# A change to a kernel

A Trainium2 kernel in raw Bass. Each change is traced through the code before it is run; then its result is given, and at the end why.

## The inputs

From the reference program:

~~~python
D_MODEL = 1024
BATCH = 1
SEQ = 2048
DEPTH = 1
D_MIX = 2 * D_MODEL
S5_WIDTH = D_MIX // 4
S5_GROUP = 16
S5_GROUPS = S5_WIDTH // S5_GROUP
S5_STATE = 64
S5_DT_MIN = 1e-3
S5_DT_MAX = 1e-1
SSD_HEADDIM = 64
SSD_WIDTH = 3 * D_MIX // 8
SSD_HEADS = SSD_WIDTH // SSD_HEADDIM
SSD_GROUPS = 2
SSD_STATE = 128
SSD_CONV = 4
SSD_CHUNK = 128
SSD_XBC = SSD_WIDTH + 2 * SSD_GROUPS * SSD_STATE
MLSTM_WIDTH = D_MIX - S5_WIDTH - SSD_WIDTH
MLSTM_HEADS = 6
MLSTM_VDIM = MLSTM_WIDTH // MLSTM_HEADS
MLSTM_QKDIM = MLSTM_VDIM // 2
MLSTM_QK = MLSTM_HEADS * MLSTM_QKDIM
MLSTM_CONV = 4
MLSTM_CHUNK = 64
D_FF = ((8 * D_MODEL // 3 + 255) // 256) * 256
NORM_EPS = 1e-6
IN_SPLIT_SIZES = (S5_WIDTH, SSD_WIDTH, SSD_XBC, SSD_HEADS, 2 * MLSTM_QK, MLSTM_WIDTH,
                  MLSTM_HEADS, MLSTM_HEADS, MLSTM_WIDTH)
D_IN = sum(IN_SPLIT_SIZES)
kernel_name = "hybrid_s5_ssd_mlstm_parallel_heads"
~~~

The reference program's inputs, by name, type and shape:

~~~text
x: float32 [1, 2048, 1024]
norm_pre_mix: float32 [1, 1024]
w_in: float32 [1, 1024, 4888]
s5_lambda_re: float32 [1, 32, 64]
s5_lambda_im: float32 [1, 32, 64]
s5_log_step: float32 [1, 32]
s5_b_re: float32 [1, 32, 64, 16]
s5_b_im: float32 [1, 32, 64, 16]
s5_c_re: float32 [1, 32, 16, 64]
s5_c_im: float32 [1, 32, 16, 64]
s5_d: float32 [1, 32, 16]
s5_w_glu: float32 [1, 512, 512]
s5_b_glu: float32 [1, 512]
ssd_conv_w: float32 [1, 4, 1280]
ssd_conv_b: float32 [1, 1280]
ssd_dt_bias: float32 [1, 12]
ssd_a_log: float32 [1, 12]
ssd_d: float32 [1, 12]
ssd_norm: float32 [1, 768]
mlstm_conv_w: float32 [1, 4, 768]
mlstm_conv_b: float32 [1, 768]
mlstm_b_i: float32 [1, 6]
mlstm_b_f: float32 [1, 6]
w_out: float32 [1, 2048, 1024]
norm_post_mix: float32 [1, 1024]
norm_pre_ffn: float32 [1, 1024]
w_gate: float32 [1, 1024, 2816]
w_up: float32 [1, 1024, 2816]
w_down: float32 [1, 2816, 1024]
norm_post_ffn: float32 [1, 1024]
~~~

## The kernel

This version passes the check below. Parts that the changes do not touch are left out, as marked.

~~~python
import math
from contextlib import ExitStack
import concourse.bass as bass
import numpy as np
from concourse import mybir
F32 = mybir.dt.float32
F32R = mybir.dt.float32r
ALU = mybir.AluOpType
ACT = mybir.ActivationFunctionType
ds = bass.ds
P = 128
T, D = 2048, 1024
KD = D // P
TT = T // P
NB = 512
# ... lines 16 to 19 left out
XW, HS, HD, NG, NS = 768, 12, 64, 2, 128
VW, HM, DK, DV = 768, 6, 64, 128
# ... lines 22 to 24 left out
UT, CT, CTT = 4, 16, 12
# ... lines 26 to 36 left out
    def sb(name, shape, dt=F32):
        return ctx.enter_context(nc.sbuf_tensor(name, shape, dt))
# ... lines 39 to 44 left out
def step(eng, ins, sem, value):
    ins.then_inc(sem, 1)
    eng.wait_ge(sem, value)
# ... lines 48 to 51 left out
class Chain:
    def __init__(self, eng, sem):
        self.eng, self.sem, self.base, self.k = eng, sem, 0, 0
# ... lines 55 to 60 left out
    def __call__(self, ins):
        self.k += 1
        step(self.eng, ins, self.sem, self.base + self.k)
# ... lines 64 to 72 left out
def phase_channels(nc, x_t, gain_pre, w_chan, conv_w, conv_b, ident, lam_re, lam_im, log_step, b_re, b_im, c_re, c_im, skip,
# ... lines 74 to 81 left out
    with ExitStack() as ctx:
        sb, ps, sem = scope(nc, ctx)
# ... lines 84 to 115 left out
        const_in, set_ok, act_chain, dve_chain = (sem("c_" + s) for s in ("const_in", "set_ok", "act_chain", "dve_chain"))
# ... lines 117 to 132 left out
        def _(sp):
# ... lines 134 to 141 left out
            def send_record(e, at, part, sent, made):
                sp.wait_ge(made, e + 1)
                width = part.shape[-1]
                sp.dma_start(rec_dram[2 * e:2 * e + 2, :, at:at + width].rearrange("q p m -> p q m"), part).then_inc(sent, 16)
# ... lines 146 to 183 left out
            def send_tok(c):
                m, q = divmod(c, BLK)
                if m < CTT:
# ... lines 187 to 220 left out
            for b in range(2):
                sp.wait_ge(tok_sent[b], 16 * CTT * BLK // 2)
        @block.scalar
        def _(act):
# ... lines 225 to 283 left out
            act.wait_ge(set_ok, 1)
# ... lines 285 to 317 left out
        def _(dve):
# ... lines 319 to 334 left out
            def taps(c):
                m, s = c // BLK, c % RING
                dve.wait_ge(evac_ok, BLK * FIRST + c + 1)
                if c >= RING:
                    if m - 1 < CTT:
# ... lines 340 to 350 left out
            def token_major(c):
                if c // BLK < CTT:
# ... lines 353 to 419 left out
            def rotations():
# ... lines 421 to 427 left out
                for part in (lo_t, hi_t):
                    chain(nc.vector.memset(part[:, :, 0, 0:1], 1.0))
                    chain(nc.vector.memset(part[:, :, 1, 0:1], 0.0))
                    for n in (1, 2, 4, 8):
                        c, s = (a.unsqueeze(2).to_broadcast([P, Q, n]) for a in now)
                        t = tmp.rearrange("p q n -> p (q n)")[:, 0:Q * n].rearrange("p (q n) -> p q n", q=Q)
                        product(part[:, :, 0, n:2 * n], part[:, :, 1, n:2 * n], c, s, part[:, :, 0, 0:n], part[:, :, 1, 0:n], t)
# ... lines 435 to 487 left out
            nc.vector.memset(ones[:], 1.0).then_inc(set_ok, 1)
# ... lines 489 to 516 left out
        def _(pe):
# ... lines 518 to 552 left out
            def transposes(c):
                if c // BLK < CTT:
# ... lines 555 to 558 left out
                        last = nc.tensor.transpose(tr_banks[:, c % 2, a * P:(a + 1) * P],
                                                   conv[:, c % RING, a * P:(a + 1) * P], ident_sb[:])
                    last.then_inc(tr_ok, 1)
            def setup(c):
                e, s = divmod(c, 8)
                if s == 2:
                    pe.wait_ge(w_ok, e + 1)
                    if e >= 1:
                        pe.wait_ge(wt_ok, e)
                        pe.wait_ge(kern_ok, e)
                    for q in range(2):
                        for r, w in enumerate((w_re, w_im)):
                            last = nc.tensor.transpose(wt_bank[:, (2 * q + r) * P:(2 * q + r + 1) * P],
                                                       w[:, q].rearrange("p h j -> p (h j)"), ident_sb[:])
                    last.then_inc(wt_tr, 1)
                elif s == 5:
                    pe.wait_ge(ca_ok, e + 1)
                    pe.wait_ge(wt_ok, e + 1)
                    for g in range(2):
                        lanes = slice(g * S5P, (g + 1) * S5P)
                        for q in range(2):
                            for r, b_in in enumerate((bbr, bbi)):
                                last = nc.tensor.matmul(k_banks[g][:, q, :],
                                                        b_in[lanes, 2 * e + q, :], ca[lanes, q, r, 0:J * S5H],
                                                        start=r == 0, stop=r == 1)
                    last.then_inc(k_mm, 1)
            pe.wait_ge(set_ok, 1)
            sums(0)
            pe.wait_ge(wlo_ok, 1)
            for q in range(BLK):
                first_products(q)
                if q + 1 < BLK:
                    sums(q + 1)
                products(1, q)
            pe.wait_ge(const_in, 64)
            for n in range(2, TILES):
                for q in range(BLK):
                    products(n, q)
                    c = BLK * (n - FIRST) + q
                    if c >= 2:
                        transposes(c - 2)
                    if c >= 0:
                        setup(c)
ROWS = 64
FR, IR = 32, 64
NBC = HS + HM
B_T, C_T, K_T, Q_T = (0, 1), (2, 6), 3, 7
X_C, B_C, K_C = 0, XW, XW + NG * NS + NS
HG = HS // NG
GW = HG * HD
HP = HM // 2
DA = DV + 1
NT = (XW + VW) // P
LOADS = 4
MH = 3
MASKED = (12, 15, 0, 3, 6, 9)
KM = DMIX // P
WG, WM = 4, 2
GK = XW // P
UNITS_T = 9
GROUPS_T = 5
SLOTS = BLK * UNITS_T * 4
def mixer_memory(nc):
    with ExitStack() as ctx:
        def sb(name, shape, dt=F32):
            return ctx.enter_context(nc.sbuf_tensor("m_" + name, shape, dt))
        tok_cols = sb("tok_cols", [P, TT, 4, ROWS])
        bc0, ch0, tk0, zo0 = sb("bc0", [P, NBC, P]), sb("ch0", [P, CT - CH0, P]), sb("tk0", [P, CTT * P]), sb("zo0", [P, XW + VW])
        ident_sb, mask, skip, gain = sb("ident", [P, P]), sb("mask", [P, P]), sb("skip", [P, HS]), sb("gain", [P, GK])
        decay, decay_m = sb("decay", [P, HS, TT]), sb("decay_m", [P, HP, TT])
        c_state = sb("c", [P, HP, DA])
        sb("pad_a", [P, 640])
        bc1, ch1 = sb("bc1", [P, NBC, P]), sb("ch1", [P, CT - CH0, P])
        c_old, den, stat = sb("c_old", [P, HP, DA]), sb("den", [P, 3, 2, HP]), sb("stat", [P, 4, NG])
# ... lines 633 to 649 stand in the diff
    w_raw = gate_rows[:, 0:WM * NB].rearrange("p (k m) -> p k m", k=WM)
    va = gate_rows[:, WM * NB:WM * NB + HM * DA].rearrange("p (h v) -> p h v", h=HM), va1
    AHEAD, AHEAD_MASK, AHEAD_EXP, AHEAD_W = 112, 124, 132, 116
    (expo_ok, mask_ok, xde_ok, xskip_ok, ve_ok, offs_ok) = (
        sem("m_" + n) for n in ("expo_ok", "mask_ok", "xde_ok", "xskip_ok", "ve_ok", "offs_ok"))
    (qk_mm, cb_mm, off_mm, diag_mm, state_mm, inter_mm, pv_mm, c_mm, tr_ok, acc_mm) = (
        sem("m_" + n) for n in ("qk_mm", "cb_mm", "off_mm", "diag_mm", "state_mm", "inter_mm", "pv_mm", "c_mm", "tr_ok",
                                "acc_mm"))
    (g_ok, gm_ok, off_read, diag_read, gated_ok, h_ok, inter_read, num_ok, c_ok, mean_ok, y_ok, ylo_ok) = (
        sem("m_" + n) for n in ("g_ok", "gm_ok", "off_read", "diag_read", "gated_ok", "h_ok", "inter_read",
                                "num_ok", "c_ok", "mean_ok", "y_ok", "ylo_ok"))
    (ssq_ok, yn_ok, yhi_ok, part_ok, whi_ok, wlo_ok) = (
        sem("m_" + n) for n in ("ssq_ok", "yn_ok", "yhi_ok", "part_ok", "whi_ok", "wlo_ok"))
    bc_in = sem("m_bc_in0"), sem("m_bc_in1")
    const_in, in_, w_in = sem("m_const_in"), (sem("m_in0"), sem("m_in1")), sem("m_w_in")
    y_sent, part_sent = (sem("m_y_sent0"), sem("m_y_sent1")), (sem("m_part_sent0"), sem("m_part_sent1"))
    dve_chain, act_chain, pool_chain, set_ok = (sem("m_" + s) for s in ("dve_chain", "act_chain", "pool_chain", "set_ok"))
    def split(slot, part):
        g, r = divmod(slot - AHEAD_W - 2, 4)
        if r == 0 and 0 <= g < NT // WM:
            part(g)
    def over(a, n):
        return a.unsqueeze(2).to_broadcast([P, a.shape[1], n])
    def col(c, k, first, n):
        return tok_cols[:, c, k, first:first + n]
    def col_eo(c, k):
        return col(c, k, FR, HM).rearrange("p (i e) -> p e i", e=2)
    def over_eo(a, n):
        return a.unsqueeze(3).to_broadcast([P, 2, HP, n])
    def sync(sp):
        def load_bc(c):
            b = c % 2
            if c >= 2:
                sp.wait_ge(pv_mm, c - 1)
            sp.dma_start(bc[b][:].rearrange("p r t -> p (r t)"),
                         rows_dram[c].rearrange("r t -> (r t)").partition_broadcast(P)).then_inc(bc_in[b], 16)
        def load_ch(c):
            if c >= 2:
                sp.wait_ge(c_mm, c - 1)
                sp.wait_ge(ve_ok, c - 1)
            sp.dma_start(ch[c % 2][:], conv_dram[CH0:CT, :, c * P:(c + 1) * P].rearrange("a p t -> p a t")).then_inc(in_[c % 2], 16)
        def load_va(c):
            sp.dma_start(va[c % 2][:, :, 0:DV], tokmaj_dram[c * P:(c + 1) * P, XW + VW:].rearrange("t (h v) -> t h v", h=HM)
                         ).then_inc(in_[c % 2], 16)
        def load_tk(c):
            sp.dma_start(tk[c % 2][:], tok_dram[c * P:(c + 1) * P, :]).then_inc(in_[c % 2], 16)
        def load_zo(c):
            if c >= 2:
                sp.wait_ge(y_ok, c - 1)
            sp.dma_start(zo[c % 2][:], tokmaj_dram[c * P:(c + 1) * P, 0:XW + VW]).then_inc(in_[c % 2], 16)
        def load_w(g):
            if g:
                sp.wait_ge(wlo_ok, g)
            sp.dma_start(w_raw, w_tiles[:, UT + WM * g:UT + WM * (g + 1), 0:NB]).then_inc(w_in, 16)
        def ahead(slot):
            if slot == AHEAD:
                blocks_done(sp)
                rows_ready(sp)
                tiles_sent(sp, BLK - 1)
                for dst, src in ((ident_sb[:], ident), (skip[:], ssd_skip.partition_broadcast(P)), (gain[:], norm_gain),
                                 (tok_cols[:].rearrange("p c k r -> p (c k r)"), tokc_dram.rearrange("p b n -> p (b n)")),
                                 (decay[:].rearrange("p h c -> p (h c)"),
                                  decay_dram[0:HS].rearrange("h c -> (h c)").partition_broadcast(P))):
                    sp.dma_start(dst, src).then_inc(const_in, 16)
                for e in range(2):
                    sp.dma_start(decay_m[e * DK:(e + 1) * DK],
                                 decay_dram[HS:NBC].rearrange("(i e) c -> e i c", e=2)[e].partition_broadcast(DK)
                                 ).then_inc(const_in, 16)
            elif slot == AHEAD + 2:
                load_bc(0)
                load_ch(0)
            elif slot == AHEAD + 4:
                load_tk(0)
                load_zo(0)
            elif slot == AHEAD + 6:
                sp.wait_ge(set_ok, 1)
                load_va(0)
            g, r = divmod(slot - AHEAD_W, 4)
            if r == 0 and 0 <= g < NT // WM:
# ... lines 729 to 734 stand in the diff
                if c == 1:
                    sp.wait_ge(set_ok, 2)
                load_va(c)
                load_tk(c)
                load_zo(c)
        return ahead, rest
    def scalar(act):
        chain = Chain(act, act_chain)
        def upper_w(g):
            act.wait_ge(w_in, 16 * (g + 1))
            if WM * g < GK:
                for k in range(WM * g, WM * (g + 1)):
                    ins = nc.scalar.activation(w_hi[:, k, :], w_raw[:, k % WM], ACT.Copy, scale=gain[:, k:k + 1])
            else:
                ins = nc.scalar.activation(w_hi[:, WM * g:WM * (g + 1), :], w_raw, ACT.Copy)
            ins.then_inc(whi_ok, 1)
        def exponentials(c, first, last):
            b = c % 2
            for h in range(first, last):
                if h % MH == 0:
                    act.wait_ge(mask_ok, NBC // MH * c + MASKED.index(h) + 1)
                bias = col(c, 1, h, 1) if h < HS else col(c, 0, FR + h - HS, 1)
                ins = nc.scalar.activation(bc[b][:, h, :], bc[b][:, h, :], ACT.Exp, bias=bias)
            ins.then_inc(expo_ok, 1)
        def squares(c):
            act.wait_ge(gated_ok, c + 1)
            for g in range(NG):
                ins = nc.scalar.activation(sq[:], y[:, c % 2, g * GW:(g + 1) * GW], ACT.Square,
                                           accum_out=stat[:, 0, g:g + 1])
                if g < NG - 1:
                    chain(ins)
                else:
                    step(act, ins, ssq_ok, c + 1)
        def norm(c):
            act.wait_ge(mean_ok, c + 1)
            chain(nc.scalar.activation(stat[:, 2, :], stat[:, 1, :], ACT.Ln))
            chain(nc.scalar.activation(stat[:, 3, :], stat[:, 2, :], ACT.Exp, scale=-0.5))
            for g in range(NG):
                at = y[:, c % 2, g * GW:(g + 1) * GW]
                ins = nc.scalar.activation(at, at, ACT.Copy, scale=stat[:, 3, g:g + 1])
            ins.then_inc(yn_ok, 1)
        def upper_y(c, n):
            act.wait_ge(tr_ok, 3 * c + n + 1)
            if n == 0 and c >= 2:
                act.wait_ge(acc_mm, c - 1)
                act.wait_ge(y_sent[c % 2], 32 * (c // 2))
            nc.scalar.activation(y_hi[:, c % 2, 4 * n:4 * n + 4, :].rearrange("p a t -> p (a t)"), tr_bank[:],
                                 ACT.Copy).then_inc(yhi_ok, 1)
        def send_y(c):
            act.wait_ge(yhi_ok, 3 * (c + 1))
            act.wait_ge(ylo_ok, 3 * (c + 1))
            for dst, src in ((yhi_dram, y_hi), (ylo_dram, y_lo)):
                act.dma_start(dst[c, :, UT:, :], src[:, c % 2].bitcast(F32)).then_inc(y_sent[c % 2], 16)
        def partial(c):
            act.wait_ge(acc_mm, c + 1)
            if c >= 2:
                act.wait_ge(part_sent[c % 2], 16 * (c // 2))
            step(act, nc.scalar.activation(part[:, c % 2], acc[:, c % 2], ACT.Copy), part_ok, c + 1)
            act.dma_start(first_dram[c * P:(c + 1) * P, :], part[:, c % 2]).then_inc(part_sent[c % 2], 16)
        def ahead(slot):
            if slot == AHEAD + 5:
                act.wait_ge(const_in, 16 * 7)
            split(slot, upper_w)
            if slot == AHEAD_EXP:
                nc.scalar.preload_act_table_set("natural_log_exp_and_others")
                exponentials(0, HS, NBC)
            elif slot == AHEAD_EXP + 1:
                exponentials(0, 0, HG)
            elif slot == AHEAD_EXP + 2:
                exponentials(0, HG, HS)
        def rest():
            nc.scalar.preload_act_table_set("natural_log_exp_and_others")
            tokens_done(act)
            for c in range(TT + 2):
                if 1 <= c <= TT:
                    upper_y(c - 1, 0)
                    upper_y(c - 1, 1)
                if c + 1 < TT:
# ... lines 813 to 818 stand in the diff
                    exponentials(c + 1, 0, HG)
                if c < TT:
                    norm(c)
                if c + 1 < TT:
                    exponentials(c + 1, HG, HS)
                if 1 <= c <= TT:
                    send_y(c - 1)
                if c >= 2:
                    partial(c - 2)
            for b in range(2):
                act.wait_ge(y_sent[b], 32 * TT // 2)
                act.wait_ge(part_sent[b], 16 * TT // 2)
        return ahead, rest
    def gpsimd(pool):
        def masked(c):
            pool.wait_ge(bc_in[c % 2], (c // 2 + 1) * 16)
            for h in MASKED:
                part = bc[c % 2][:, h:h + MH]
                nc.gpsimd.tensor_tensor(part, part, mask[:].unsqueeze(1).to_broadcast([P, MH, P]), ALU.add
                                        ).then_inc(mask_ok, 1)
        def products(c):
            b = c % 2
            x = tk[b][:, X_C:X_C + XW].rearrange("p (h d) -> p h d", h=HS)
            pool.wait_ge(in_[b], (c // 2 + 1) * 16 * LOADS)
            if c >= 1:
                pool.wait_ge(state_mm, c)
            nc.gpsimd.tensor_tensor(xde[:], x, over(col(c, 3, 0, HS), HD), ALU.mult).then_inc(xde_ok, 1)
            if c >= 1:
                pool.wait_ge(offs_ok, c)
            step(pool, nc.gpsimd.tensor_tensor(xskip[:], x, over(skip[:], HD), ALU.mult), xskip_ok, c + 1)
        def ahead(slot):
            if slot == AHEAD + 3:
                blocks_done(pool)
                step(pool, nc.gpsimd.memset(mask[:], 0.0), pool_chain, 1)
                step(pool, nc.gpsimd.affine_select(out=mask[:], in_=mask[:], compare_op=ALU.is_ge, fill=-1e30, base=0,
                                                   pattern=[[1, P]], channel_multiplier=-1), pool_chain, 2)
                nc.gpsimd.memset(va[0][:, :, DV:DA], 1.0).then_inc(set_ok, 1)
            elif slot == AHEAD_MASK:
                pool.wait_ge(const_in, 16 * 7)
                masked(0)
        def rest():
            tokens_done(pool)
            nc.gpsimd.memset(va[1][:, :, DV:DA], 1.0).then_inc(set_ok, 1)
            for c in range(TT):
                products(c)
                pool.wait_ge(off_read, c + 1)
                nc.gpsimd.tensor_tensor(off[:], off[:], xskip[:], ALU.add).then_inc(offs_ok, 1)
                if c >= 1:
                    pool.wait_ge(c_mm, c)
                nc.gpsimd.tensor_tensor(ve[:], va[c % 2][:], over(col(c, 2, FR, HM), DA), ALU.mult).then_inc(ve_ok, 1)
                if c + 1 < TT:
                    masked(c + 1)
        return ahead, rest
    def vector(dve):
        chain = Chain(dve, dve_chain)
        tt, stt = nc.vector.tensor_tensor, nc.vector.scalar_tensor_tensor
        mul, add = ALU.mult, ALU.add
        def lower_w(g):
            dve.wait_ge(whi_ok, g + 1)
            if WM * g < GK:
                for k in range(WM * g, WM * (g + 1)):
                    ins = stt(w_lo[:, k, :], w_raw[:, k % WM], gain[:, k:k + 1], w_hi[:, k, :].bitcast(F32),
                              mul, ALU.subtract)
            else:
                ins = tt(w_lo[:, WM * g:WM * (g + 1), :], w_raw, w_hi[:, WM * g:WM * (g + 1), :].bitcast(F32),
                         ALU.subtract)
            ins.then_inc(wlo_ok, 1)
        def lower_y(c, n):
            dve.wait_ge(yhi_ok, 3 * c + n + 1)
            at = y_hi[:, c % 2, 4 * n:4 * n + 4, :].rearrange("p a t -> p (a t)")
            tt(y_lo[:, c % 2, 4 * n:4 * n + 4, :].rearrange("p a t -> p (a t)"), tr_bank[:], at.bitcast(F32),
               ALU.subtract).then_inc(ylo_ok, 1)
        def ahead(slot):
            if slot == AHEAD + 4:
                blocks_done(dve)
                nc.vector.memset(c_state[:], 0.0).then_inc(c_ok, 1)
            elif slot == AHEAD + 5:
                dve.wait_ge(const_in, 16 * 7)
            split(slot, lower_w)
        def rest():
            tokens_done(dve)
            nc.vector.memset(h_state[:], 0.0).then_inc(h_ok, 1)
            dve.wait_ge(h_ok, 1)
            dve.wait_ge(c_ok, 1)
            for c in range(TT + 1):
                b = c % 2
                if c == TT:
                    for n in range(3):
                        lower_y(c - 1, n)
                    break
                dve.wait_ge(in_[b], (c // 2 + 1) * 16 * LOADS)
                dve.wait_ge(qk_mm, c + 1)
                dve.wait_ge(expo_ok, 3 * c + 1)
                for e in range(2):
                    g = bc[b][:, HS + e:NBC:2, :]
                    stt(g, g, DK ** -0.5, bank_x[:, e, 0:HP * P].rearrange("p (i t) -> p i t", i=HP), mul, mul
                        ).then_inc(gm_ok, 1)
                dve.wait_ge(cb_mm, c + 1)
                for g in range(NG):
                    dve.wait_ge(expo_ok, 3 * c + 2 + g)
                    e = bc[b][:, g * HG:(g + 1) * HG, :]
                    tt(e, e, bank_y[:, 0, g * P:(g + 1) * P].unsqueeze(1).to_broadcast([P, HG, P]), mul).then_inc(g_ok, 1)
                chain(tt(h_old[:], h_state[:], decay[:, :, c:c + 1].to_broadcast([P, HS, HD]), mul))
                chain(tt(c_old[:], c_state[:], decay_m[:, :, c:c + 1].to_broadcast([P, HP, DA]), mul))
                dve.wait_ge(off_mm, c + 1)
                if c >= 1:
                    dve.wait_ge(diag_read, c)
                o4 = off[:].rearrange("p (g h) d -> p g h d", g=NG)
                f4 = col(c, 2, 0, HS).rearrange("p (g h) -> p g h", g=NG).unsqueeze(3).to_broadcast([P, NG, HG, HD])
                tt(o4, bank_x[:, :, 0:GW].rearrange("p g (h d) -> p g h d", h=HG), f4, mul).then_inc(off_read, 1)
                if c >= 1:
                    lower_y(c - 1, 0)
                dve.wait_ge(diag_mm, c + 1)
# ... lines 932 to 937 stand in the diff
                if c >= 1:
                    lower_y(c - 1, 1)
                dve.wait_ge(state_mm, c + 1)
                step(dve, tt(h_state[:].rearrange("p (g h) d -> p g (h d)", g=NG),
                             h_old[:].rearrange("p (g h) d -> p g (h d)", g=NG), bank_x[:, :, 0:GW], add), h_ok, c + 2)
                dve.wait_ge(inter_mm, c + 1)
                step(dve, tt(inter[:], bank_y[:, :, 0:HP * DA].rearrange("p e (i v) -> p e i v", i=HP),
                             over_eo(col_eo(c, 1), DA), mul), inter_read, c + 1)
                if c >= 1:
                    lower_y(c - 1, 2)
                dve.wait_ge(pv_mm, c + 1)
                step(dve, tt(num[:], bank_x[:, :, 0:HP * DA].rearrange("p e (i v) -> p e i v", i=HP), inter[:], add),
                     num_ok, c + 1)
                dve.wait_ge(ssq_ok, c + 1)
                nc.vector.tensor_scalar(stat[:, 1, :], stat[:, 0, :], 1.0 / GW, EPS, mul, add).then_inc(mean_ok, 1)
                dve.wait_ge(c_mm, c + 1)
                step(dve, tt(c_state[:], c_old[:], bank_y[:, 0, 0:HP * DA].rearrange("p (i v) -> p i v", i=HP), add),
                     c_ok, c + 2)
                d = num[:, :, :, DV]
                chain(stt(den[:, 0], d, -1.0, d, mul, ALU.max))
                chain(tt(den[:, 1], den[:, 0], col_eo(c, 3), ALU.max))
                chain(nc.vector.reciprocal(den[:, 2], den[:, 1]))
                for h in range(HM):
                    e, i = h % 2, h // 2
                    at = slice(XW + h * DV, XW + (h + 1) * DV)
                    ins = stt(y[:, b, at], num[:, e, i, 0:DV], den[:, 2, e, i:i + 1], zo[b][:, at], mul, mul)
                    if h < HM - 1:
                        chain(ins)
                    else:
                        step(dve, ins, y_ok, c + 1)
        return ahead, rest
    def tensor(pe):
        mm = nc.tensor.matmul
        def project(c, first, last):
            if c < 0:
                return
            if first == 0:
                pe.wait_ge(ylo_ok, 3 * (c + 1))
                if c >= 2:
                    pe.wait_ge(part_ok, c - 1)
            for k in range(first, last):
                pe.wait_ge(wlo_ok, k // WM + 1)
                for j, (a, w) in enumerate(((y_hi, w_hi), (y_lo, w_hi), (y_hi, w_lo))):
                    ins = mm(acc[:, c % 2, :], a[:, c % 2, k, :], w[:, k, :], start=k == 0 and j == 0,
                             stop=k == NT - 1 and j == 2)
            if last == NT:
                ins.then_inc(acc_mm, 1)
        def transposes(c, n):
            if c < 0:
                return
            if n == 0:
                pe.wait_ge(yn_ok, c + 1)
            elif n == 1:
                pe.wait_ge(y_ok, c + 1)
            if c or n:
                pe.wait_ge(ylo_ok, 3 * c + n)
            for a in range(4):
                t = n * 4 + a
                last = nc.tensor.transpose(tr_bank[:, a * P:(a + 1) * P], y[:, c % 2, t * P:(t + 1) * P], ident_sb[:])
            last.then_inc(tr_ok, 1)
        def rest():
            banks_free(pe)
            pe.wait_ge(const_in, 16 * 7)
            for c in range(TT):
                b = c % 2
                pe.wait_ge(in_[b], (c // 2 + 1) * 16 * LOADS)
                if c >= 1:
                    pe.wait_ge(num_ok, c)
                for i in range(HP):
                    for e in range(2):
                        rows = slice(e * DK, (e + 1) * DK)
                        last = mm(bank_x[:, e, i * P:(i + 1) * P], ch[b][rows, K_T + i, :], ch[b][rows, Q_T + i, :],
                                  start=True, stop=True)
                last.then_inc(qk_mm, 1)
# ... lines 1012 to 1041 left out
                for i in range(HP):
                    for e in range(2):
                        rows = slice(e * DK, (e + 1) * DK)
                        last = mm(bank_y[:, e, i * DA:(i + 1) * DA], ch[b][rows, Q_T + i, :], c_state[rows, i, :],
# ... lines 1046 to 1050 left out
                for h in range(HM):
                    e, i = h % 2, h // 2
                    last = mm(bank_x[:, e, i * DA:(i + 1) * DA], bc[b][:, HS + h, :], va[b][:, h, :], start=True, stop=True)
# ... lines 1054 to 1057 left out
                for h in range(HM):
                    e, i = h % 2, h // 2
                    last = mm(bank_y[e * DK:(e + 1) * DK, 0, i * DA:(i + 1) * DA], tk[b][:, K_C + h * DK:K_C + (h + 1) * DK],
# ... lines 1061 to 1069 left out
def phase_tokens(nc, w_tok, h_hi, h_lo, gate_rows, rho, rec_dram, kern_dram, u_dram, g_dram, gate_bias, gate_sign, gate_log, ident,
# ... lines 1071 to 1075 left out
    PARTS = (((ACT.Silu, 0, 0, NB),),
             ((ACT.Silu, 0, NB, NB // 2), (ACT.Copy, NB // 2, XW + VW + NB, NB // 2)),
             ((ACT.Copy, 0, XW + VW, NB),),
             ((ACT.Sigmoid, 0, XW, NB),),
             ((ACT.Sigmoid, 0, XW + NB, NB // 2),))
    GATE_STEP = 9
    S5_SLOT, S5_STEP = 40, 3
    GLU_SLOT, GLU_STEP = 98, 12
    CH = NB // P
    with ExitStack() as ctx:
        sb, ps, sem = scope(nc, ctx)
        raw = sb("t_raw", [P, 4 * NB])
        w_hi, w_lo = sb("t_w_hi", [P, 2, 4 * NB], F32R), sb("t_w_lo", [P, 2, 4 * NB], F32R)
        out = sb("t_out", [P, 2, NB])
        arena = sb("t_arena", [P, 6784])
        ident_sb, bg = sb("t_ident", [P, P]), sb("t_bg", [P, UT])
        bias, sign, alog, neg_a = sb("t_bias", [P, 1]), sb("t_sign", [ROWS, 1]), sb("t_log", [ROWS, 1]), sb("t_neg_a", [ROWS, 1])
        ends, m_ends = sb("t_ends", [ROWS, TT + 1]), sb("t_m_ends", [ROWS, TT + 1])
        m_prev, decay = sb("t_m_prev", [ROWS, TT]), sb("t_decay", [ROWS, TT])
        banks = ps("t_banks", [P, 4, NB])
        side = ps("t_side", [P, 4, NB])
        def at(first, size):
            return arena[:, first:first + size]
        x, e_, u, lnu, sp_, cum, mask, run_max, col_c, col_d = (at(NB * i, NB)[0:ROWS] for i in range(10))
        beta, col_b = e_, u
        tokc = at(NB * 10, 2 * NB)
        g_banks = side[:, 0:2].rearrange("p b n -> p (b n)").rearrange("p (c k r) -> p c k r", c=CH, k=4)
        rec = at(0, 2 * REC).rearrange("p (b m) -> p b m", b=2)
        kern = at(2 * REC, 4 * P).rearrange("p (b g m) -> p b g m", b=2, g=2)
        xs = at(2624, 2 * NB).rearrange("p (b g c) -> p b g c", b=2, g=2)
        prod = at(3648, 4 * NCH).rearrange("p (r c) -> p r c", r=4)
        rot = at(4672, 2 * NCH).rearrange("p (r c) -> p r c", r=2)
        before = at(5184, 4 * NCH).rearrange("p (b r c) -> p b r c", b=2, r=2)
        ys = at(6208, NB).rearrange("p (g c) -> p g c", g=2)
        in_bank = side[:, 0:2].rearrange("p b (r c) -> p b r c", r=2)
        out_bank = side[:, 2:4, 0:NCH]
        wg = at(0, UT * S5W).rearrange("p (k m) -> p k m", k=UT)
        g = at(2048, UT * NB).rearrange("p (k t) -> p k t", k=UT)
        gate = at(4096, NB)
        y_lo, y_hi = ([at(4608 + (2 * i + j) * NB, NB) for i in range(2)] for j in range(2))
        glu_bank = side[:, 0:2]
        whi_ok, wlo_ok, unit_mm, tile_mm, evac_ok = (
            sem("t_" + s) for s in ("whi_ok", "wlo_ok", "unit_mm", "tile_mm", "evac_ok"))
        raw_in = sem("t_raw_in0"), sem("t_raw_in1")
        out_sent = (sem("t_out_sent0"), sem("t_out_sent1"))
        const_in, dve_chain, act_chain = sem("t_const_in"), sem("t_dve_chain"), sem("t_act_chain")
        neg_a_ok, abs_ok, exp_ok, one_plus_ok, ln_ok, args_ok, factors_ok, cols_ok, tr_ok, tokc_ok = (
            sem("t_" + s) for s in ("neg_a_ok", "abs_ok", "exp_ok", "one_plus_ok", "ln_ok", "args_ok", "factors_ok", "cols_ok",
                                    "tr_ok", "tokc_ok"))
        rows_sent, tokc_sent, decay_sent = sem("t_rows_sent"), sem("t_tokc_sent"), sem("t_decay_sent")
        in_mm, prod_ok, before_ok, out_mm, gelu_ok = (
            sem("t_" + s) for s in ("in_mm", "prod_ok", "before_ok", "out_mm", "gelu_ok"))
        s5_in, y_sent = (sem("t_s5_in0"), sem("t_s5_in1")), sem("t_y_sent")
        wg_in, g_in, glu_mm, gate_ok, y_ok, yhi_ok, ylo_ok = (
            sem("t_" + s) for s in ("wg_in", "g_in", "glu_mm", "gate_ok", "y_ok", "yhi_ok", "ylo_ok"))
        part_sent = sem("t_part_sent0"), sem("t_part_sent1")
        block = ctx.enter_context(nc.Block())
        f, s_ = slice(FR, FR + HM), slice(0, HS)
        def chunks(a):
            return a.rearrange("p (c t) -> p c t", t=P)
        def wide(a, n):
            return a.unsqueeze(2).to_broadcast([n, CH, P])
        def group(unit):
            b, i = divmod(unit, UNITS_T)
            return (b * GROUPS_T + i // 2) if i % 2 or i == UNITS_T - 1 else None
        def finished(eng, unit):
            n = group(unit)
            if n is None:
                eng.wait_ge(unit_mm, sum(group(v) is None for v in range(unit + 1)))
            else:
                eng.wait_ge(tile_mm, QT * (n + 1))
        def sends(e):
            before_e = [n for n in range(e) if n % 2 == e % 2]
            return sum(len(PARTS[n // QT % GROUPS_T]) for n in before_e)
        def s5_step(slot):
            q, r = divmod(slot - S5_SLOT, S5_STEP)
            return q if r == 0 and 0 <= q <= Q else None
        def glu_step(slot):
            b, r = divmod(slot - GLU_SLOT, GLU_STEP)
            return UT * b + r // 2 if 0 <= b < BLK and r % 2 == 0 and r < 2 * UT else None
        TILES_T = QT * GROUPS_T
        def blocks_done(eng):
# ... lines 1158 to 1163 stand in the diff
                eng.wait_ge(part_sent[b], 32 * UT * BLK // 2)
        def rows_ready(eng):
            eng.wait_ge(rows_sent, 32 * BLK)
            eng.wait_ge(tokc_sent, 16 * BLK)
            eng.wait_ge(decay_sent, 32)
        def tiles_sent(eng, blocks):
            for b in range(2):
                eng.wait_ge(out_sent[b], 16 * sends(TILES_T * blocks + b))
        def banks_free(pe):
            pe.wait_ge(evac_ok, TILES_T * BLK)
            pe.wait_ge(gelu_ok, Q)
            pe.wait_ge(gate_ok, UT * BLK)
# ... lines 1176 to 1182 stand in the diff
            def load(unit, half):
                cols = slice(half * 2 * NB, (half + 1) * 2 * NB)
                if unit:
                    sp.wait_ge(wlo_ok, 2 * (unit - 1) + half + 1)
                sp.dma_start(raw[:, cols], w_tok[unit % UNITS_T, :, cols]).then_inc(raw_in[half], 16)
            def gates(slot):
                c, r = divmod(slot, GATE_STEP)
                if c < BLK and r == 6:
                    sp.wait_ge(args_ok, c + 1)
                    tiles = slice(CH * c, CH * (c + 1))
                    sp.dma_start(rows_dram[tiles, 0:HS, :].rearrange("c r t -> r c t"), chunks(cum[s_, :])).then_inc(rows_sent, 16)
                    sp.dma_start(rows_dram[tiles, HS:NBC, :].rearrange("c r t -> r c t"), chunks(lnu[f, :])).then_inc(rows_sent, 16)
                elif 1 <= c <= BLK and r == 0:
                    sp.wait_ge(tokc_ok, 2 * c)
                    sp.dma_start(tokc_dram[:, c - 1], tokc).then_inc(tokc_sent, 16)
                    if c == BLK:
                        sp.dma_start(decay_dram[0:HS, :], decay[s_, :]).then_inc(decay_sent, 16)
                        sp.dma_start(decay_dram[HS:NBC, :], decay[f, :]).then_inc(decay_sent, 16)
            def load_s5(q):
                if q == 0:
                    sp.wait_ge(tr_ok, BLK)
                    sp.wait_ge(rows_sent, 32 * BLK)
                elif q >= 2:
                    sp.wait_ge(out_mm, q - 1)
                sp.dma_start(rec[:, q % 2], rec_dram[q]).then_inc(s5_in[q % 2], 16)
                sp.dma_start(kern[:, q % 2], kern_dram[2 * q:2 * q + 2].rearrange("g p m -> p g m")).then_inc(s5_in[q % 2], 16)
                sp.dma_start(xs[:, q % 2], u_dram[2 * q * S5H:2 * (q + 1) * S5H].rearrange("(g h) j c -> (h j) g c", g=2)
                             ).then_inc(s5_in[q % 2], 16)
            def load_glu():
                sp.wait_ge(out_mm, Q)
                sp.dma_start(wg, w_glu).then_inc(wg_in, 16)
            def load_g(b, ks):
                if b == 0:
                    sp.wait_ge(y_sent, 16 * J * Q)
                else:
                    sp.wait_ge(glu_mm, UT * b)
                    sp.wait_ge(y_ok, UT * (b - 1) + ks[-1] + 1)
                for k in ks:
                    sp.dma_start(g[:, k].rearrange("p (j c) -> p j c", j=J),
                                 g_dram[:, k * P:(k + 1) * P, b * NB // J:(b + 1) * NB // J].rearrange("j p c -> p j c")
                                 ).then_inc(g_in, 16)
            def send_y(n):
                b, m = divmod(n, UT)
                sp.wait_ge(yhi_ok, n + 1)
                sp.wait_ge(ylo_ok, n + 1)
                for dst, part in ((yhi_dram, y_hi[n % 2]), (ylo_dram, y_lo[n % 2])):
                    sp.dma_start(dst[QT * b:QT * (b + 1), :, m, :].rearrange("n p t -> p n t"), chunks(part)).then_inc(part_sent[n % 2], 16)
            load(0, 0)
            load(0, 1)
            for dst, src in ((bias[:], gate_bias), (sign[:], gate_sign), (alog[:], gate_log), (ident_sb[:], ident), (bg[:], b_glu)):
                sp.dma_start(dst, src).then_inc(const_in, 16)
            load(1, 0)
            load(1, 1)
            for unit in range(UNITS):
                for t in range(4):
                    if t < 2 and unit + 2 < UNITS:
                        load(unit + 2, t)
                    slot = 4 * unit + t
                    gates(slot)
                    if slot == GATE_STEP * BLK:
                        load_s5(0)
                        load_s5(1)
                    q = s5_step(slot)
                    if q is not None and 1 <= q < Q - 1:
                        load_s5(q + 1)
                    if q == Q:
                        load_glu()
                    if slot == GLU_SLOT - 6:
                        load_g(0, range(UT))
                    n = glu_step(slot - 2)
                    if n is not None:
                        reload = n % UT == UT - 1 and n + 1 < UT * BLK
                        if reload:
                            load_g(n // UT + 1, range(UT - 1))
# ... lines 1257 to 1366 left out
        def _(dve):
# ... lines 1368 to 1376 left out
            def gates(slot):
# ... lines 1378 to 1405 left out
                elif r == 1:
                    chain(ts(u[f, :], gate_rows[IR:IR + HM, cols], bias[IR:IR + HM, :], None, add))
# ... lines 1408 to 1414 left out
                elif r == 3:
                    end, m_end = chunks(cum)[:, :, P - 1], chunks(run_max[f, :])[:, :, P - 1]
                    chain(tt(chunks(x[f, :]), wide(m_prev[f, tiles], HM), chunks(run_max[f, :]), sub))
# ... lines 1418 to 1420 left out
                    chain(tt(chunks(col_c[f, :]), chunks(sp_[f, :]), wide(m_end, HM), sub))
# ... lines 1422 to 1570 left out
        sb, ps, sem = scope(nc, ctx)
# ... lines 1572 to 1791 left out
def phase_ffn(nc, w_gu, w_dn, gain_post, hq_dram, sop_dram, top_dram, x1_dram, out):
    out_tiles = out[0].rearrange("(n p) d -> n p d", p=P)
    HALF = 2 * NB
    with ExitStack() as ctx:
# ... lines 1796 to 1804 left out
        def sb(name, shape, dt=F32):
            return ctx.enter_context(nc.sbuf_tensor(name, shape, dt))
# ... lines 1807 to 1828 left out
        def staging(b, s, half):
            area = s % 3 if b == 0 else 0
            part = (h_raw[:, half], snap[:, 2 + half].rearrange("p g n -> p (g n)"),
                    a[:, 2 * half:2 * half + 2].rearrange("p a n -> p (a n)"))[area]
            count = s // 3 + 1 if b == 0 else 3 + s + 1
            return part, 2 * area + half, 16 * count
# ... lines 1835 to 1840 left out
        def _(sp):
# ... lines 1842 to 1846 left out
            def load_h(b, s):
                for half in range(2):
                    part, i, _ = staging(b, s, half)
# ... lines 1850 to 1855 left out
                    sp.dma_start(part, src).then_inc(h_in[i], 16)
# ... lines 1857 to 1951 left out
        def _(act):
            chain = Chain(act, act_chain)
            def upper_h(b, s):
                for half in range(2):
                    part, i, value = staging(b, s, half)
# ... lines 1957 to 1959 left out
                    nc.scalar.activation(bop[:, s, 0, 2 * half:2 * half + 2, :].rearrange("p k t -> p (k t)"), part, ACT.Copy
# ... lines 1961 to 2026 left out
            for t in range(STEPS * UPS + 1):
# ... lines 2028 to 2034 left out
                for part in range(STEPS):
                    if t == STEPS * (FU - 1) + (1, 3, 4, 6, 7, 9, 10)[part]:
                        upper_h(1, part)
# ... lines 2038 to 2063 left out
        def _(dve):
            chain = Chain(dve, dve_chain)
            tt, stt, sub, add = nc.vector.tensor_tensor, nc.vector.scalar_tensor_tensor, ALU.subtract, ALU.add
            def lower_h(b, s):
                for half in range(2):
                    part, _, _ = staging(b, s, half)
                    dve.wait_ge(hhi_ok, 2 * (STEPS * b + s) + half + 1)
                    ks = slice(2 * half, 2 * half + 2)
                    tt(bop[:, s, 1, ks, :].rearrange("p k t -> p (k t)"), part,
# ... lines 2073 to 2174 left out
            for t in range(STEPS * UPS + 1):
# ... lines 2176 to 2190 left out
                for part in range(STEPS):
                    if t == STEPS * (FU - 1) + (1, 3, 4, 6, 7, 9, 10)[part]:
                        lower_h(1, part)
# ... lines 2194 to 2283 left out
def layer(nc, x, x_t, w_chan, w_tok, conv_w, conv_b, gate_bias, gate_sign, gate_log, ident, gain_pre,
# ... lines 2285 to 2291 left out
    conv_dram, tok_dram = dram("conv", [CT, P, T]), dram("tok", [T, CTT * P])
    tokmaj_dram = dram("tokmaj", [T, XW + 2 * VW])
# ... lines 2294 to 2297 left out
    with ExitStack() as gates:
        gate_rows = gates.enter_context(nc.sbuf_tensor("gate_rows", [P, T], F32))
# ... lines 2300 to 2311 left out
def laid_out(I):
# ... lines 2313 to 2328 left out
    def padded(shape, **parts):
        a = np.zeros(shape, np.float32)
        for part, at in ((parts["dt"], 0), (parts["f"], FR), (parts["i"], IR)):
            a[..., at:at + part.shape[-1]] = part
# ... lines 2333 to 2337 left out
    edges = np.cumsum([0, S5W, XW, XW + 2 * NG * NS, HS, 2 * HM * DK, VW, HM, HM, VW])
    u, z, xbc, dt, qk, v, i_, f_, o_ = (p["w_in"][:, a:b] for a, b in zip(edges, edges[1:]))
    def conv_order(ssd, mlstm):
        split, half = XW + (NG + 1) * NS, HM * DK
# ... lines 2342 to 2385 left out
~~~

## The check

Each version is built for the chip and then run in the instruction-level simulator with its race detector on. The run must end, and the outputs must be finite and agree with the reference within bounds. A version can fail by a data race, a semaphore race, a deadlock, NaN or inf, wrong values, a read of memory that it has not written, or a refusal by the build. The simulator fills memory that was never written with NaN and refuses most reads of bytes that still belong to an earlier tile.

## Change 1, to the kernel above

~~~diff
--- before.py
+++ after.py
@@ -633,17 +633,17 @@
         sb("pad_b", [P, 88])
         w_hi, w_lo = sb("w_hi", [P, NT, NB], F32R), sb("w_lo", [P, NT, NB], F32R)
         y_hi, y_lo = sb("y_hi", [P, 2, NT, P], F32R), sb("y_lo", [P, 2, NT, P], F32R)
-        y, part = sb("y", [P, 2, XW + VW]), sb("part", [P, 2, NB])
-        tk1, zo1, va1 = sb("tk1", [P, CTT * P]), sb("zo1", [P, XW + VW]), sb("va1", [P, HM, DA])
         xde, xskip, off, h_state, h_old = (sb(s, [P, HS, HD]) for s in ("xde", "xskip", "off", "h", "h_old"))
         ve, sq = sb("ve", [P, HM, DA]), sb("sq", [P, GW], mybir.dt.bfloat16)
         inter, num = sb("inter", [P, 2, HP, DA]), sb("num", [P, 2, HP, DA])
+        y, part = sb("y", [P, 2, XW + VW]), sb("part", [P, 2, NB])
+        tk1, zo1, va1 = sb("tk1", [P, CTT * P]), sb("zo1", [P, XW + VW]), sb("va1", [P, HM, DA])
         bc, ch, tk, zo = (bc0, bc1), (ch0, ch1), (tk0, tk1), (zo0, zo1)
     return (tok_cols, bc, ch, ident_sb, mask, skip, gain, decay, decay_m, c_state, den, stat, y, part, tk, zo, va1,
             xde, xskip, off, h_state, h_old, c_old, y_hi, ve, sq, w_hi, w_lo, y_lo, inter, num)
 def mixers(nc, sem, memory, bank_x, bank_y, tr_bank, acc, gate_rows, rows_dram, decay_dram, tokc_dram, conv_dram, tok_dram,
            tokmaj_dram, ssd_skip, norm_gain, ident, w_out, yhi_dram, ylo_dram, first_dram,
-           blocks_done, tokens_done, rows_ready, tiles_sent, banks_free):
+           blocks_done, tokens_done, stores_done, rows_ready, tiles_sent, banks_free):
     (tok_cols, bc, ch, ident_sb, mask, skip, gain, decay, decay_m, c_state, den, stat, y, part, tk, zo, va1,
      xde, xskip, off, h_state, h_old, c_old, y_hi, ve, sq, w_hi, w_lo, y_lo, inter, num) = memory
     w_tiles = w_out.rearrange("(k p) m -> p k m", p=P)
@@ -729,6 +729,7 @@
                 load_w(g)
         def rest():
             tokens_done(sp)
+            stores_done(sp)
             for c in range(1, TT):
                 load_bc(c)
                 load_ch(c)
@@ -813,6 +814,8 @@
                     exponentials(c + 1, HS, NBC)
                 if 1 <= c <= TT:
                     upper_y(c - 1, 2)
+                if c == 0:
+                    stores_done(act)
                 if c < TT:
                     squares(c)
                 if c + 1 < TT:
@@ -932,6 +935,8 @@
                 dve.wait_ge(offs_ok, c + 1)
                 if c >= 2:
                     dve.wait_ge(tr_ok, 3 * (c - 1))
+                if c == 0:
+                    stores_done(dve)
                 yg = y[:, b, 0:XW].rearrange("p (g m) -> p g m", g=NG)
                 step(dve, tt(yg, bank_y[:, :, 0:GW], off[:].rearrange("p (g h) d -> p g (h d)", g=NG), add), diag_read, c + 1)
                 tt(y[:, b, 0:XW], y[:, b, 0:XW], zo[b][:, 0:XW], mul).then_inc(gated_ok, 1)
@@ -1158,6 +1163,7 @@
             eng.wait_ge(tile_mm, TILES_T * (BLK - 1))
         def tokens_done(eng):
             eng.wait_ge(tile_mm, TILES_T * BLK)
+        def stores_done(eng):
             eng.wait_ge(evac_ok, TILES_T * BLK)
             tiles_sent(eng, BLK)
             for b in range(2):
@@ -1176,7 +1182,7 @@
         m_sync, m_scalar, m_gpsimd, m_vector, m_tensor = mixers(
             nc, sem, memory, side[:, 2:4], side[:, 0:2], banks[:, 0], banks[:, 1:3], gate_rows, rows_dram, decay_dram, tokc_dram,
             conv_dram, tok_dram, tokmaj_dram, ssd_skip, norm_gain, ident, w_out, yhi_dram, ylo_dram, first_dram,
-            blocks_done, tokens_done, rows_ready, tiles_sent, banks_free)
+            blocks_done, tokens_done, stores_done, rows_ready, tiles_sent, banks_free)
         @block.sync
         def _(sp):
             mixers_ahead, mixers_rest = m_sync(sp)
~~~

### Trace

1. The hunks, in order.
 - `mixer_memory`: `y, part` and `tk1, zo1, va1` move from before `xde` to after `num`. Shapes and the total size stay the same.
 - `mixers` signature: takes a new `stores_done`.
 - `sync.rest`: `stores_done(sp)` follows `tokens_done(sp)`.
 - `scalar.rest`: `stores_done(act)` at c == 0, before `squares(0)`.
 - `vector.rest`: `stores_done(dve)` at c == 0, before the first write of `y`.
 - Token phase: `tokens_done` keeps only `tile_mm`; `evac_ok`, `tiles_sent` and `part_sent` move into `stores_done`.
 - Call site: passes the new name.

2. Layout, in floats per partition. Mixer memory: 4096 + 2304 + 1280 + 1536 + 1536 up to `zo0` gives 10752; `ident` to `c_state` brings 11653; `pad_a` gives about 12288. `bc1` to `pad_b` ends at about 16384. `w_hi` and `w_lo` (6144 each) end at 28672; `y_hi` and `y_lo` (3072 each) end at 34816. The allocation lines of `h_hi`/`h_lo` are left out, but the pads fit two 16384-float operands (KD*T) followed by the `t_` tensors: `t_raw` 32768–34816, `t_w_hi` and `t_w_lo` 34816–43008, `t_out` 43008–44032, `t_arena` 44032–50816.

3. New places. `xde, xskip, off, h, h_old` take 3840, to 38656; `ve` 774 and `sq` 192 reach 39622; `inter` and `num` reach 41170. All lie in `t_w_hi`/`t_w_lo`. `y` is 41170–44242 (end of `t_w_lo`, all of `t_out`, start of the arena). `part` ends at 45266, `tk1` at 46802, `zo1` at 48338, `va1` at 49112. The last three lie wholly in the arena. Before the change `va1` was at about 41978–42752, in `t_w_lo`.

4. Is `tile_mm` enough for `xde` to `num`? The token weights there are read by matmuls, and `tile_mm` at TILES_T*BLK = 20*4-style full count follows the last of them. In fact TILES_T is QT * GROUPS_T, with QT not printed; the wait is for the total in either case. Pool's `xde`, `xskip`, `ve` and Vector's `h_state`, `off`, `inter`, `num` are covered.

5. Are Sync's loads covered? For c = 1, `load_tk`, `load_zo` and `load_va` come after `stores_done(sp)`, which waits `part_sent[b]` at 32 * UT * BLK // 2. Closed.

6. Scalar: at c = 0 `exponentials(1, HS, NBC)` touches `bc1` in the `h_hi` area only; `norm(0)` writes `y` after `stores_done(act)`. `partial` begins at c = 2. Vector: trip 0 writes `h_old`, `c_old`, `off` first; `y` follows `stores_done(dve)`. Both hold.

7. PE: `banks_free` still waits `evac_ok`, `gelu_ok`, `gate_ok`, so the PSUM banks are guarded as before.

8. Pool has no hunk. Its `rest` is `tokens_done(pool)` and then `nc.gpsimd.memset(va[1][:, :, DV:DA], 1.0)`. Does anything else hold that write? `va1` starts at arena offset about 4306; the memset columns are 4306 + 129h + 128: 4434, 4563, 4692, 4821, 4950, 5079. The arena holds `gate` at 4096–4608 and `y_lo[0]` at 4608–5120. Four columns are inside `y_lo[0]`; an alignment shift of some tens of floats keeps overlap.

9. Who still uses `y_lo[0]`? GLU step b = 3 starts at slot 98 + 36 = 134; n = 12..15 fall at 134, 136, 138, 140. n = 14 fills `y_lo[0]`, and Sync's `send_y(14)` reads it into `ylo_dram` with `part_sent[0]`. The last units finish at slot 143, and `tile_mm` comes from PE matmuls, which no printed line ties to that DMA. The Trainium skill's DMA page says a DMA's completion is known from its full semaphore count; only `stores_done` waits for the final `part_sent`, and Pool never calls it.

10. Could an earlier Pool wait cover it? `masked(0)` waits `bc_in[0]` and `const_in`, both issued before the final GLU tiles. The `set_ok` count that Sync awaits at c = 1 orders Sync after Pool, not Pool after the store. The old `tokens_done(pool)` carried the `part_sent` wait; it is gone.

11. Deadlock: each added wait is for stores already issued earlier on Sync's or for work from the token loop, so none is circular.

12. Ranking: the single fault is Pool's memset of `va1` against the DMA read of `y_lo[0]` (and possibly Vector's use of `gate`), unordered on every schedule. The race detector is expected to report it before any value comparison.

Verdict before the run: it fails with a data race (chance of passing: 7 in 100).

### Result

The version failed with a data race.

~~~text
RaceCondition: Single-core race (core 0)
WRITE(m_va1) without proper synchronization with prior op READ(t_arena) that updates t_part_sent0 to 256, but this WRITE only waited on t_part_sent0 >= 224 since its last clear or decrement (84 increments before that are not counted). The prior op is SDMA packets on HWDGE queue of SP (qSPDynamicHW) engines 0,1,2,3,4,5,6,7,8,9,10,11,12,13,14,15 (#436 on engine 0).
Prior Instruction I-5816 :  SP DMACopy out=[dt.float32@y_lo_set+3145984:[[2048, 128], [262144, 4], [1, 128]]] in=[dt.float32@t_arena_set+4608:[[6784, 128], [128, 4], [1, 128]]] queue=qSPDynamicHW mode=Copy oob_is_err=True cce_op=AluOpType.bypass single_packet=False ant_dge_precooked=True  update:S[t_part_sent0]+=16
Current Instruction I-6299 :  PL Memset wait:S[t_tile_mm]>=80 out=[dt.float32@m_va1_set+128:[[774, 128], [129, 6]]] mode=Const constant=1065353216  update:S[m_set_ok]++1
~~~

## Trying a fix

Steps 8 to 10 found this fault. I-6299 is Pool's memset of `va[1]` at `m_va1`+128, gated here by `t_tile_mm` >= 80; I-5816 is `send_y(14)` reading `t_arena`+4608, `y_lo[0]`. Its increment takes `t_part_sent0` from 240 to 256; Pool's known wait is 224.

~~~diff
--- before.py
+++ after.py
@@ -862,7 +862,9 @@
         def rest():
             tokens_done(pool)
-            nc.gpsimd.memset(va[1][:, :, DV:DA], 1.0).then_inc(set_ok, 1)
             for c in range(TT):
                 products(c)
+                if c == 0:
+                    stores_done(pool)
+                    nc.gpsimd.memset(va[1][:, :, DV:DA], 1.0).then_inc(set_ok, 1)
                 pool.wait_ge(off_read, c + 1)
                 nc.gpsimd.tensor_tensor(off[:], off[:], xskip[:], ALU.add).then_inc(offs_ok, 1)
~~~

`stores_done(pool)` waits for both full `part_sent` counts before the memset, while `products(0)` keeps its early start in the old weight area. `set_ok` still reaches 2 before `load_va(1)`, and `products(0)` needs only chunk 0's loads, so no cycle with Sync appears. The completed sends also follow the last use of `gate`. The remaining risk is a race on the moved tensors, in left-out lines, that the first report hid. Chance of passing: 90 in 100.

The patched version passed the check.

The run confirms that the patch cures the reported race without a deadlock; the patched version was not run on a chip. `stores_done(pool)` also waits for `evac_ok` and the output sends, more than this memset needs, and Pool gives up running chunk 0's add into `off` and its product into `ve` before the stores have finished. The forecast's "also follow the last use of `gate`" is only likely, since it rests on left-out lines.

## Why change 1 failed

The deciding rule, from the message and the Trainium skill's DMA page, is that only the full semaphore count shows a DMA finished.

Before the change two things protected the memset: `va1` lay in `t_w_lo`, whose last readers are the token matmuls, and `tokens_done(pool)` itself waited for `part_sent`. The change took away both.

A chip could send 1.0 into `ylo_dram`, or lose ones of `va1` if `y_lo[0]` is filled after the memset; the lines that fill it are left out. Neither was run.

The trace in hindsight. The trace's forecast was right, and by the real cause. Steps 8 to 10 decided it and hold.

The column offsets in step 8 are a recount from an estimated start of `va1`, about 4306, since the message does not print that address. Step 2 rests on left-out lines for `h_hi`/`h_lo`; that the two buffers overlap is settled by the message.

The second suspicion, which by the same layout concerns the two columns in `gate`, is not named by the message, and no run tested it alone. In the patched version it is likely closed: `stores_done(pool)` waits for both `part_sent` totals, and those sends come after the last `y_lo` and `y_hi`.

To carry over. When a wait helper is split and buffers move in the same change, list every engine that called the old helper, and check for each one which old buffers its writes now overlap and whether the waits it kept cover the last reads and writes there, those of DMAs included.
